# A change to a kernel

A Trainium2 kernel in raw Bass. Each change is traced through the code before it is run; then its result is given, and at the end why.

## The inputs

From the reference program:

~~~python
D_MODEL = 1024
BATCH = 1
SEQ = 512
DEPTH = 2
GRID_W = 64
CTX_LEN = 256
HEAD_DIM = 64
N_Q_HEADS = 8
N_KV_HEADS = 2
GQA_GROUP = N_Q_HEADS // N_KV_HEADS
ATTN_WIDTH = N_Q_HEADS * HEAD_DIM
KV_WIDTH = N_KV_HEADS * HEAD_DIM
CONV_GROUPS = 4
CONV_WIDTH = CONV_GROUPS * 64
CONV_K = 3
FOURIER_GROUPS = 4
FOURIER_GROUP_DIM = 64
FOURIER_WIDTH = FOURIER_GROUPS * FOURIER_GROUP_DIM
N_BRANCHES = 3
D_FF = 4 * D_MODEL
Q_BLOCK = 128
ROPE_THETA = 10000.0
ROPE_HALF = HEAD_DIM // 2
EPS = 1e-6
N_MOD = 6
OFF_B = 0
OFF_C = OFF_B + CONV_WIDTH
OFF_X = OFF_C + CONV_WIDTH
OFF_F = OFF_X + CONV_WIDTH
OFF_Q = OFF_F + FOURIER_WIDTH
OFF_K = OFF_Q + ATTN_WIDTH
OFF_V = OFF_K + KV_WIDTH
OFF_G = OFF_V + KV_WIDTH
IN_WIDTH = OFF_G + N_BRANCHES * D_MODEL
N_EVEN = (DEPTH + 1) // 2
N_ODD = DEPTH // 2
CONF_WIDTH = D_MODEL // 2
CONF_KERNEL = 31
LRU_WIDTH = D_MODEL // 2
LRU_HEADS = 8
LRU_HEAD_DIM = LRU_WIDTH // LRU_HEADS
LRU_CONV = 4
LRU_C = 8.0
AB_OUT = CONF_WIDTH + LRU_WIDTH
def setup_inputs(seed=0):
    out = dict(first_inputs(seed))
    for name, value in second_inputs(seed + 1).items():
        if name != "x":
            out[name + "_2"] = value
    return out
def setup_inputs(seed=0):
    import zlib
    import numpy as np
    out = dict(_drawn_inputs(seed))
    spreads = {}
    factors = {'ctx': 2.874,
     'g_q': 8.0,
     'g_k': 8.0,
     'conf_ln_b_2': 3.896,
     'lru_b_a_2': 22.341,
     'lru_b_x_2': 8.0}
    for name, (base, spread) in spreads.items():
        noise = np.random.default_rng([zlib.crc32(name.encode()), seed]).standard_normal(out[name].shape)
        drawn = base * np.exp(spread * noise) if base else spread * noise
        out[name] = __import__('jax').numpy.asarray(drawn.astype(out[name].dtype))
    for name, factor in factors.items():
        out[name] = (out[name] * factor).astype(out[name].dtype)
    return out
~~~

## The kernel

This version passes the check below. Parts that the changes do not touch are left out, as marked.

~~~python
from contextlib import ExitStack
import numpy as np
import concourse.bass as bass
from concourse import mybir
F32 = mybir.dt.float32
F32R = mybir.dt.float32r
ALU = mybir.AluOpType
ACT = mybir.ActivationFunctionType
AX_X = mybir.AxisListType.X
P = 128
D = 1024
KB = D // P
SEQ = 512
CTX = 256
DEPTH = 2
HEAD = 64
N_HEADS = 8
# ... lines 18 to 21 left out
R = 4
# ... lines 23 to 77 left out
    def add(kind, n, layer=0, stream="main"):
# ... lines 79 to 161 left out
        for first, n in FFN_GROUPS:
# ... lines 163 to 170 left out
    for kind, layer, stream, at in plan()[0]:
# ... lines 172 to 286 left out
class Counts:
    def __init__(self):
        self.n, self.i, self.per, self.at = {}, None, {}, {}
    def now(self, sem, more=0):
        n = self.n.get(id(sem), 0) + more
        if self.i is not None and id(sem) in self.per:
            return self.i * self.per[id(sem)] + n
        assert self.i is None or n - more == self.at.get(id(sem), 0), "a count that changes in a loop"
        return n
    def next(self, sem, n=1):
        self.n[id(sem)] = self.n.get(id(sem), 0) + n
        return self.now(sem)
# ... lines 299 to 307 left out
def build(nc, ws, vecs, mats, ropes, x_in, ctx_in, bv_in, out, upto=None):
# ... lines 309 to 312 left out
    with ExitStack() as stack:
        def sb(name, shape, dt=F32):
            return stack.enter_context(nc.sbuf_tensor(name, shape, dt))
        def sem(name):
            return stack.enter_context(nc.semaphore(name))
# ... lines 318 to 322 left out
        h_hi = sb("h_hi", [P, KB, SEQ], F32R)
        h_lo = sb("h_lo", [P, KB, SEQ], F32R)
        y_hi = sb("y_hi", [P, KB, SEQ], F32R)
        y_lo = sb("y_lo", [P, KB, SEQ], F32R)
# ... lines 327 to 337 left out
        small = sb("small", [P, 64])
# ... lines 339 to 348 left out
        bank = [stack.enter_context(nc.psum_tensor(f"bank{i}", [P, SEQ], F32)) for i in range(4, 8)]
        ring = stack.enter_context(nc.psum_tensor("ring", [P, R, SEQ], F32))
# ... lines 351 to 367 left out
        def head_out(h):
            return z[:, h // 2 + 4 * (h % 2), :]
        def v(name, i=0):
            return vec[:, VCOL[name][0] + i:VCOL[name][0] + i + 1]
# ... lines 372 to 379 left out
        tile_done = sem("tile_done")
# ... lines 381 to 384 left out
        root_ready = sem("root_ready")
        t_ready = sem("t_ready")
        hi_ready = sem("hi_ready")
        lo_ready = sem("lo_ready")
# ... lines 389 to 451 left out
        s_v_first = sem("first_values_ready")
        s_act = sem("activated")
        s_lam = sem("decay_ready")
        s_row = sem("gate_rows_ready")
        s_col = sem("gate_columns_ready")
        s_copied = sem("row_copied")
        s_gated = sem("numerator_gated")
        s_bc = sem("row_spread")
        s_diag = sem("diagonal_ready")
        s_thr = sem("threshold_ready")
        s_qk_hi = sem("qk_upper_ready")
        s_prod = sem("weights_ready")
        s_prod_hi = sem("weights_upper_ready")
        s_den = sem("denominator_ready")
        s_den_sq = sem("denominator_squared")
        s_total = sem("head_total_ready")
        s_acc = sem("squares_summed")
        s_rstd = sem("rstd_ready")
        s_rspread = sem("rstd_spread")
        s_first = sem("first_mod_weights_multiplied")
# ... lines 472 to 489 left out
        def first_row(i, half):
            return ring[0:2, 2 * i + half, :]
# ... lines 492 to 500 left out
        def summed(kind, layer, stream):
            return kind in ("roots", "norm2", "post_mix", "post_ffn") or (kind, layer) == ("pre_mix", 0)
        def first_roots(stream):
            return small[:, 56:60] if stream == "main" else small[:, 60:64]
# ... lines 505 to 512 left out
        def summed_at(kind, layer, stream):
            return 0 if (kind, layer, stream) == ("roots", 0, "ctx") else 2
        root_cols, rstd_cols = small[:, 48:52], small[:, 52:56]
# ... lines 516 to 524 left out
        class Fill:
            def __init__(self, layer, stream, first, shares):
# ... lines 527 to 550 left out
                total = sum(cost[kind] for kind, _ in self.tiles)
# ... lines 552 to 598 left out
        def square_at(k, first, last=None):
# ... lines 600 to 612 left out
        def grouped(eng, n, first, body, C, per=None, size=R):
# ... lines 614 to 677 left out
        def _(act):
            C = Counts()
            def split(c, off=0):
# ... lines 681 to 684 left out
                act.wait_ge(tile_done, off + (t + 1))
                nc.scalar.activation(w_hi[:, t % R, :], raw[:, t % R, :], ACT.Copy).then_inc(w_hi_ready, 1)
            def done(c, off=0):
                act.wait_ge(tile_done, off + (c + 1 + R))
# ... lines 689 to 698 left out
            def root(ps, T, count):
                nc.scalar.activation(scr[:, 2, :T], ps[:, :T], ACT.Sqrt, bias=eps[:, 0:1], scale=1.0 / count)\
                    .then_inc(root_ready, 1)
            def upper(n, src, dst, bias=None):
                for k in range(n):
                    act.wait_ge(t_ready, C.next(t_ready))
                    if bias is None:
                        nc.scalar.activation(dst(k), src(k), ACT.Copy).then_inc(hi_ready, 1)
                    else:
                        nc.scalar.activation(dst(k), src(k), ACT.Identity, bias=bias(k)).then_inc(hi_ready, 1)
            def column_roots(T, cols=root_cols):
                for tt in range(T // P):
                    nc.scalar.activation(cols[:, tt:tt + 1], bank[tt][:, 0:1], ACT.Sqrt, bias=eps[:, 0:1],
                                         scale=1.0 / D).then_inc(root_ready, 1)
            def root_table():
                nc.scalar.activation(unused_root[:, :], eps[:, 0:1], ACT.Sqrt)
# ... lines 715 to 726 left out
            def biased(c, off, o, func, column):
                nc.scalar.activation(o, ring[:, c % R, :], func, bias=column).then_inc(evac, 1)
# ... lines 729 to 731 left out
            def ab(first):
                def tile(n, o, func, bias, scale=1.0):
# ... lines 734 to 736 left out
                    nc.scalar.activation(o, ring[:, c % R, :], func, bias=bias, scale=scale).then_inc(post, 1)
                def recurrent_upper(b):
                    act.wait_ge(s_rec, b + 1)
                    nc.scalar.activation(y_hi[:, 4 + b, :], xv[:, b, :], ACT.Copy).then_inc(s_rec_hi, 1)
# ... lines 741 to 744 left out
                def conv_input_upper(b):
                    act.wait_ge(s_ci, b + 1)
                    nc.scalar.activation(cin_hi[:, b, PAD:], z[:, b, :], ACT.Copy).then_inc(s_ci_hi, 1)
                def lru_gates(c):
                    split(c)
                    for b in range(4):
# ... lines 751 to 755 left out
                        nc.scalar.activation(z[:, 8 + b, :], bank[i][:, :], ACT.Tanh, bias=half_ba[:, b:b + 1],
                                             scale=0.5).then_inc(s_gread, 1)
                        nc.scalar.activation(scr[:, b, :], bank[i + 1][:, :], ACT.Tanh, bias=half_bx[:, b:b + 1],
                                             scale=0.5).then_inc(s_gread, 1)
# ... lines 760 to 778 left out
                def drive_roots():
                    for b in range(4):
                        act.wait_ge(s_one_less, b + 1)
                        nc.scalar.activation(scr[:, b, :], scr[:, b, :], ACT.Sqrt, scale=-0.25).then_inc(s_drive, 1)
                def lru_upper(b):
                    act.wait_ge(s_lru, b + 1)
                    nc.scalar.activation(y_hi[:, 4 + b, :], xv[:, b, :], ACT.Copy).then_inc(s_lru_hi, 1)
# ... lines 786 to 835 left out
            def mix_out(layer, first):
                for u in range(KB):
# ... lines 838 to 843 left out
                    nc.scalar.activation(square_at(u, 0, KB - 1), ring[:, c % R, :], ACT.Square).then_inc(s_mix_sq, 1)
                    nc.scalar.activation(z[:, u, :], ring[:, c % R, :], ACT.Copy).then_inc(evac, 1)
                split(first + KB)
            def residual_parts(i, first, gain):
                begun(first)
                for k in range(KB):
                    act.wait_ge(s_x, C.next(s_x))
                    nc.scalar.activation(h_hi[:, k, :], x[:, k, :], ACT.Copy, scale=v(gain, k)).then_inc(hi_ready, 1)
# ... lines 852 to 854 left out
                for u in range(4):
# ... lines 856 to 858 left out
                    nc.scalar.activation(first_raw(u), ring[:, c % R, :], ACT.Copy).then_inc(post, 1)
                act.wait_ge(ss_ready, C.next(ss_ready))
                column_roots(SEQ)
            def ffn(layer, first):
# ... lines 863 to 866 left out
                nc.scalar.activation(h_rstd, bank[0][:, :], ACT.Copy).then_inc(s_h_rstd, 1)
# ... lines 868 to 881 left out
            def ml_in(first):
# ... lines 883 to 886 left out
                nc.scalar.activation(h_rstd, bank[0][:, :], ACT.Copy).then_inc(s_h_rstd, 1)
# ... lines 888 to 900 left out
                def parts(k):
                    upper(1, lambda _: renormed(k), lambda _: y_hi[:, k, :])
                biased(0)
                biased(1)
                act.wait_ge(act_own, C.now(act_own) - 1)
                step(nc.scalar.activation(rows[1], rows[0], ACT.Abs))
                step(nc.scalar.activation(rows[1], rows[1], ACT.Exp, scale=-1.0))
# ... lines 908 to 928 left out
                act.wait_ge(act_own, C.now(act_own))
# ... lines 930 to 932 left out
            def mlstm(first):
                prod0 = C.now(s_prod)
                def query_key_parts(h):
# ... lines 936 to 938 left out
                    for o, src, scale in ((kv[s, b, :], q, 1.0), (kv[other, b, :], q, 1.0),
                                          (kv[s, b + 2, :], k, HEAD ** -0.5), (kv[0:HEAD, b + 3, :], k, HEAD ** -0.5)):
                        nc.scalar.activation(o, src, ACT.Copy, scale=scale).then_inc(s_qk_hi, 1)
                def exponentials(h, n):
                    act.wait_ge(s_diag, C.next(s_diag))
                    j = n * P
                    a_col, e = small[:, n * 8 + h:n * 8 + h + 1], scr[:, n % 2, :]
# ... lines 946 to 949 left out
                def upper_part(n):
                    act.wait_ge(s_prod, C.next(s_prod))
                    k = C.now(s_prod) - prod0 - 1
                    if k >= 2:
                        act.wait_ge(s_pv, C.now(s_pv) + k - 1)
                    j = slice(n * P, SEQ)
                    nc.scalar.activation(kv[:, 8 + 2 * (k % 2), j], scr[:, 2 + k % 2, j], ACT.Copy).then_inc(s_prod_hi, 1)
                def numerator_square(h):
                    act.wait_ge(s_pv, C.now(s_pv) + 4 * (h + 1))
                    nc.scalar.activation(xv[:, h % 2, :], ring[:, 2, :], ACT.Square).then_inc(s_on, 1)
                def row_copy(h):
                    act.wait_ge(s_bc, C.next(s_bc))
# ... lines 962 to 967 stand in the diff
                        .then_inc(hi_ready, 1)
                def fill(h, n):
                    if h == 7 and n > 1:
                        return
                    t = 2 * h + n // 2
                    c = first + t
                    if n % 2 == 0:
# ... lines 975 to 977 left out
                    if t % 2 or h == 7:
                        nc.scalar.activation(z[:, 8 + h, :], fill_bank(h, 1), ACT.Tanh, bias=o_bias[:, h:h + 1],
                                             scale=0.5).then_inc(s_gate_read, 1)
# ... lines 981 to 990 left out
                for h in range(N_HEADS):
                    for n in range(4):
                        if n == 0 and h:
                            numerator_square(h - 1)
                        if n == 2 and h + 1 < N_HEADS:
# ... lines 996 to 998 left out
                            exponentials(h, n + 2)
                        elif h + 1 < N_HEADS:
                            exponentials(h + 1, n - 2)
                        if n == 0:
                            if h:
                                act.wait_ge(s_den, h)
                            nc.scalar.activation(thr_row, bank[3][HEAD:HEAD + 1, :], ACT.Exp).then_inc(s_thr, 1)
# ... lines 1006 to 1018 stand in the diff
                    root_table()
                begun(first)
                if (layer, stream, part) == (0, "ctx", 0):
                    act.wait_ge(s_first_shift, 1)
                if part == 0 and stream == "main":
                    act.dma_start(z[:, 14:16, :], ropes.rearrange("p (a t) -> p a t", a=2)).then_inc(s_rope, 16)
# ... lines 1025 to 1027 left out
                upper(KB, lambda k: scr[:, k % 4, :T], lambda k: h_hi[:, k, :T],
                      lambda k: mod[:, layer, part * KB + k, s:s + 1])
            def first_mod(first):
                def row(i):
                    act.wait_ge(s_first, KB * (2 - i))
                    nc.scalar.activation(first_rows(i)[:, 0, :], first_row(i, 0), ACT.Copy).then_inc(s_first_rows, 1)
# ... lines 1034 to 1036 left out
                root_table()
# ... lines 1038 to 1044 left out
            def x_roots():
                act.wait_ge(s_x_sum, 1)
                nc.scalar.activation(first_roots("main"), bank[3][:, 0:4], ACT.Sqrt, bias=eps[:, 0:1], scale=1.0 / D)\
                    .then_inc(s_x_root, 1)
            def v_tile(stream, c):
# ... lines 1050 to 1052 left out
                nc.scalar.activation(z[:, 13, :T], bank[2][:, :T], ACT.Copy).then_inc(evac, 1)
            def v_upper(stream):
# ... lines 1055 to 1057 left out
                nc.scalar.activation(v_hi[:, kt:kt + T // P, :, 0:HEAD].rearrange("p k g d -> p (k g) d"),
                                     bank[3][:, :T].rearrange("p (k d) -> p k d", d=HEAD),
                                     ACT.Copy).then_inc(hi_ready, 1)
            def head_tile(layer, stream, c, n, ss0):
# ... lines 1062 to 1067 left out
                nc.scalar.activation(scr[:, (2, 3, 1, 2, 3)[n], :T], ring[:, c % R, :T], ACT.Square).then_inc(sq_ready, 1)
                nc.scalar.activation(z[:, b, :T], ring[:, c % R, :T], ACT.Copy, scale=g).then_inc(evac, 1)
            def head_roots(n, T, ss0):
                act.wait_ge(ss_ready, ss0 + n + 1)
                w = 2 * (T // P)
                nc.scalar.activation(head_root(n, w), bank[0][:, 8 * n:8 * n + w], ACT.Sqrt, bias=eps[:, 0:1],
                                     scale=1.0 / HEAD).then_inc(root_ready, 1)
                act.wait_ge(s_head_rstd, C.next(s_head_rstd))
                nc.scalar.activation(scr[:, 0, :w * HEAD].rearrange("p (g d) -> p g d", d=HEAD),
                                     head_rstd(n, w).rearrange("p (g o) -> p g o", o=1).to_broadcast([P, w, HEAD]),
                                     ACT.Copy).then_inc(s_head_rows, 1)
            def front(layer, stream, first):
                T, nf = length(stream), mix_tiles(stream)
                def z_tile(c, block):
                    split(c)
                    done(c)
                    nc.scalar.activation(z[:, block, :T], ring[:, c % R, :T], ACT.Copy).then_inc(evac, 1)
# ... lines 1085 to 1088 left out
                ss0 = C.now(ss_ready)
# ... lines 1090 to 1093 left out
                for tt in range(T // P):
                    nc.scalar.activation(y_hi[:, 4 + tt, :], bank[tt][:, :], ACT.Copy).then_inc(hi_ready, 1)
# ... lines 1096 to 1099 left out
                for fb in range(2):
                    nc.scalar.activation(by_parity(y_hi[:, 2 + fb, :T]), halves(bank[fb][:, :T]), ACT.Copy)\
                        .then_inc(hi_ready, 1)
# ... lines 1103 to 1118 left out
            def attention(layer, stream, first):
# ... lines 1120 to 1123 left out
                def fill(i):
                    for t, k in fl.share(i):
# ... lines 1126 to 1130 left out
                        if kind == "gate":
# ... lines 1132 to 1136 left out
                            nc.scalar.activation(gate_out(n)[:, :T], fl.bank(fl.job[t])[:, :], ACT.Tanh,
                                                 scale=0.5)\
                                .then_inc(s_gate_read, 1)
                        elif kind == "mod" and n % 2:
                            done(c)
                            nc.scalar.activation(fl.rows(n // 2), fl.bank(fl.job[t])[0:4, 0:256],
                                                 ACT.Copy).then_inc(s_gate_read, 1)
                def unnormed(h):
# ... lines 1145 to 1147 left out
                    nc.scalar.activation(z[s, Z_Q + b, :T], ps[0:HEAD, :T], ACT.Copy).then_inc(s_on, 1)
                    nc.scalar.activation(scr[r:r + 1, 2 + h // 4, :T], ps[HEAD:HEAD + 1, :T], ACT.Copy)\
                        .then_inc(s_on, 1)
                def shift(h):
                    act.wait_ge(s_mrow, C.next(s_mrow))
                    act.wait_ge(s_q, C.next(s_q, 2))
                    nc.scalar.activation(y_lo[SHIFT:SHIFT + 1, 6 + h % 2, :T], bank[2 + h % 2][0:1, :T], ACT.Copy,
                                         scale=-1.0).then_inc(s_shift, 1)
# ... lines 1156 to 1218 left out
            def merge(layer, stream, first):
                T = length(stream)
                def gate(m):
# ... lines 1222 to 1224 left out
                    nc.scalar.activation(attn_gate(m)[:, :T], ring[:, c % R, :T], ACT.Tanh, scale=0.5).then_inc(evac, 1)
# ... lines 1226 to 1233 left out
                for j in range(4):
                    split(first + KB + j)
                    for m in (2 * j, 2 * j + 1):
                        act.wait_ge(t_ready, C.next(t_ready))
                        nc.scalar.activation(h_hi[:, m, :T], z[:, m, :T], ACT.Copy, scale=0.5).then_inc(hi_ready, 1)
            def ff(layer, stream, first):
                T = length(stream)
                def body(c, u, off):
# ... lines 1242 to 1246 left out
                    nc.scalar.activation(scr[:, u % 2, :T], ring[:, c % R, :T], ACT.Relu).then_inc(evac, 1)
# ... lines 1248 to 1256 left out
            def kv_norm1(first):
# ... lines 1258 to 1262 left out
                nc.scalar.activation(ctx_k_square, ring[:, first % R, :CTX], ACT.Square).then_inc(sq_ready, 1)
                nc.scalar.activation(z[:, CTX_K, :CTX], ring[:, first % R, :CTX], ACT.Copy, scale=v("gk1")).then_inc(evac, 1)
                norm(1, "main", first, 0)
                done(first + 1)
                nc.scalar.activation(z[:, 13, :CTX], ring[:, (first + 1) % R, :CTX], ACT.Copy).then_inc(evac, 1)
# ... lines 1268 to 1278 left out
            nc.scalar.activation(small[:, 4:8], small[:, 0:4], ACT.Exp, scale=-1.0).then_inc(s_lam, 1)
# ... lines 1280 to 1319 left out
        def _(pe):
            C = Counts()
            def three(o, a_hi, a_lo, b_hi, b_lo, start, stop):
                nc.tensor.matmul(o, a_hi, b_hi, start=start, stop=False)
                nc.tensor.matmul(o, a_hi, b_lo, start=False, stop=False)
                return nc.tensor.matmul(o, a_lo, b_hi, start=False, stop=stop)
            def ready(c, off=0):
                pe.wait_ge(w_ready, off + (c + 1))
                pe.wait_ge(post, off + (c + 1))
            def w(c, k, n=P):
                return w_hi[:, c % R, k * n:(k + 1) * n], w_lo[:, c % R, k * n:(k + 1) * n]
            def product(c, T, a_hi, a_lo, blocks=range(KB), o=None, last=True, first_k=0, before=None):
                o = ring[:, c % R, :T] if o is None else o
                for n, k in enumerate(blocks):
                    if before:
                        before(k)
                    m = three(o, *w(c, k), a_hi[:, k, :T], a_lo[:, k, :T], n == 0, n == len(blocks) - 1)
                if last:
                    m.then_inc(tile_done, 1)
# ... lines 1339 to 1670 left out
            def merge(stream, first):
# ... lines 1672 to 1679 left out
                for j in range(4):
                    c = first + KB + j
                    ready(c)
                    for i, o in enumerate((ring[:, c % R, :T], bank[j][:, :T])):
                        for k in range(4):
                            m = three(o, *w(c, 4 * i + k), y_hi[:, 4 + k, :T], y_lo[:, 4 + k, :T], k == 0, k == 3)
                        m.then_inc(tile_done if i else s_part, 1)
# ... lines 1687 to 1722 left out
            def plain(n, first, a_hi, a_lo, split_first=KB):
                k0 = C.now(lo_ready)
                C.next(lo_ready, split_first)
                def body(c, u, off):
                    ready(c, off)
                    product(c, SEQ, a_hi, a_lo, before=blocks_ready(k0) if u == 0 and split_first else None)
                grouped(pe, n, first, body, C)
            def ab(first):
# ... lines 1731 to 1740 left out
                for b in range(4):
# ... lines 1742 to 1746 left out
                    m.then_inc(s_gate if b < 3 else tile_done, 1)
# ... lines 1748 to 1750 left out
                for b in range(4):
                    pe.wait_ge(s_ci_lo, b + 1)
                    for n, back in enumerate(PE_TAPS):
# ... lines 1754 to 1759 left out
                        if j == 7:
                            m.then_inc(tile_done, 1)
# ... lines 1762 to 1766 left out
                def mixed(n, blocks):
# ... lines 1768 to 1772 left out
                    if k == 3:
                        m.then_inc(tile_done, 1)
# ... lines 1775 to 1823 left out
            def four_abreast(first):
                k0 = C.now(lo_ready)
                C.next(lo_ready, KB)
                def block(u, k):
                    c = first + u
                    m = three(ring[:, c % R, :], *w(c, k), h_hi[:, k, :], h_lo[:, k, :], k == 0, k == KB - 1)
                    if k == KB - 1:
                        m.then_inc(tile_done, 1)
# ... lines 1832 to 1841 left out
            def deferred_spread():
                pe.wait_ge(s_rstd, C.next(s_rstd))
# ... lines 1844 to 1874 left out
            def mlstm(first):
# ... lines 1876 to 1886 left out
                def fill(h, steps):
                    for s in steps:
# ... lines 1889 to 1900 left out
                        m = three(fill_bank(h, t % 2), *w(c, k), y_hi[:, k, :], y_lo[:, k, :], k == 0, k == 7)
                        if k == 7:
                            m.then_inc(tile_done, 1)
# ... lines 1904 to 1918 left out
                def score_t(h, n):
# ... lines 1920 to 1926 left out
                    keys, o = slice(n * P, (n + 1) * P), ring[:, k % 2, n * P:]
# ... lines 1928 to 1930 left out
                def values(h, n):
# ... lines 1932 to 1936 left out
                    if n == 0 and h:
                        pe.wait_ge(s_on, C.next(s_on))
                        pe.wait_ge(s_gated, h)
# ... lines 1940 to 1943 left out
                    three(ring[:, 2, j], h_hi[:, vb, vc], h_lo[:, vb, vc], kv[:, b, j], kv[:, b + 1, j], n == 0, n == 3)
# ... lines 1945 to 1947 left out
                def total(h):
                    pe.wait_ge(s_den_sq, h + 1)
                    for tt in range(4):
                        m = nc.tensor.matmul(bank[1][:, 4 * h + tt:4 * h + tt + 1],
                                             xv[:, h % 2, tt * P:(tt + 1) * P], ones[:, 0:1], start=True, stop=True)
                    m.then_inc(s_total, 1)
                st0, p0 = C.now(s_st), C.now(s_p)
# ... lines 1955 to 1957 left out
                for h in range(N_HEADS):
                    more = h + 1 < N_HEADS
                    for n in range(4):
# ... lines 1961 to 1966 left out
                        elif n < 2:
                            fill(h, (range(6), range(6, 8))[n])
                        if n == 1 and h:
                            total(h - 1)
                        if n == 3 and more:
                            v_turned(h + 1)
                        values(h, n)
# ... lines 1974 to 1994 stand in the diff
                    first_mod()
                elif kind == "x_roots":
                    x_sums()
                elif kind == "roots":
                    pe.wait_ge(root_ready, C.now(root_ready))
                    column_sums(length(stream), True, summed_at(kind, layer, stream))
                    C.next(root_ready, length(stream) // P)
                elif kind == "norm1" and (layer, stream) != (0, "ctx"):
                    spread_rstd(length(stream), bank[0])
                elif kind == "post_ffn":
                    last_norm(ring[:, 0, :] if layer else bank[0])
# ... lines 2006 to 2012 left out
                    kv_norm1(first)
                elif kind == "attn":
                    attention(layer, stream, first)
                elif kind == "merge":
                    merge(stream, first)
                elif kind == "w_o":
                    w_o(length(stream), first)
# ... lines 2020 to 2031 stand in the diff
                    ml_in(first)
                elif kind == "mlstm":
                    mlstm(first)
                elif kind == "ff":
                    ff(layer, stream, first)
        @block.vector
        def _(dve):
# ... lines 2039 to 2042 left out
            def issue(ins, sem=dve_own):
                ins.then_inc(sem, 1)
                return C.next(sem)
# ... lines 2046 to 2048 left out
            def done(c, off=0):
                dve.wait_ge(tile_done, off + (c + 1 + R))
            def f(ap):
                return ap.bitcast(F32)
# ... lines 2053 to 2059 left out
            def lower(n, src, dst, hi, bias=None, before=None):
                if before:
                    before(0)
                for k in range(n):
                    if before and k + 1 < n:
                        before(k + 1)
                    dve.wait_ge(hi_ready, C.next(hi_ready))
# ... lines 2067 to 2076 left out
            def column_rstd(T, kept=None):
                if kept is None:
                    dve.wait_ge(root_ready, C.next(root_ready, T // P))
                else:
                    if kept is first_main:
                        dve.wait_ge(s_x_root, 1)
                    dve.wait_ge(root_ready, C.now(root_ready))
                roots = root_cols if kept is None else kept
                nc.vector.reciprocal(rstd_cols[:, :T // P], roots[:, :T // P]).then_inc(s_rstd, 1)
                C.next(s_rstd)
# ... lines 2087 to 2095 left out
            def normed_parts(T, src, gain_of, shift_of=None, kept=None, shift_made=None):
                column_rstd(T, kept)
                l0 = C.now(lo_ready)
                for k in range(KB + 1):
                    if k < KB:
                        if k >= 4:
                            dve.wait_ge(lo_ready, l0 + k - 3)
                        nc.vector.scalar_tensor_tensor(scr[:, k % 4, :T], src[:, k, :T], gain_of(k), bank[0][:, :T],
                                                       ALU.mult, ALU.mult).then_inc(t_ready, 1)
                        C.next(t_ready)
                    if shift_made:
                        shift_made(k)
                    if k:
                        n = k - 1
                        dve.wait_ge(hi_ready, C.next(hi_ready))
                        nc.vector.scalar_tensor_tensor(h_lo[:, n, :T], scr[:, n % 4, :T], shift_of(n) if shift_of else 0.0,
                                                       f(h_hi[:, n, :T]), ALU.add, ALU.subtract).then_inc(lo_ready, 1)
                        C.next(lo_ready)
            def add_squares(src, T, start=False, at_block=2):
                total = scr[:, at_block, :T]
                if start:
                    step(nc.vector.tensor_tensor(total, src, src, ALU.mult))
# ... lines 2118 to 2157 left out
            def v_lower(stream):
                T = length(stream)
                kt = 0 if stream == "main" else SEQ // P
                dve.wait_ge(hi_ready, C.next(hi_ready))
# ... lines 2162 to 2165 left out
            def head_rstds(n, T):
                w = 2 * (T // P)
                dve.wait_ge(root_ready, C.next(root_ready))
                nc.vector.reciprocal(head_rstd(n, w), head_root(n, w)).then_inc(s_head_rstd, 1)
            def head_normed(n, T, main, block=None):
# ... lines 2171 to 2200 left out
            def front(layer, stream, first):
# ... lines 2202 to 2213 left out
                for tt in range(T // P):
                    dve.wait_ge(hi_ready, C.next(hi_ready))
# ... lines 2216 to 2223 left out
                for fb in range(2):
                    dve.wait_ge(hi_ready, C.next(hi_ready))
# ... lines 2226 to 2278 left out
            def attention(layer, stream, first):
# ... lines 2280 to 2320 left out
                def parts():
# ... lines 2322 to 2326 left out
                    nc.vector.tensor_tensor(y_lo[:, b, :T], src, f(y_hi[:, b, :T]), ALU.subtract).then_inc(s_p, 1)
# ... lines 2328 to 2436 left out
            def ff(layer, stream, first):
                T = length(stream)
                def mod_step(u):
                    for n in range(len(MOD_STEPS)):
                        if MOD_AT[n] == u:
# ... lines 2442 to 2448 left out
                            else:
                                dve.wait_ge(s_mod_read, n - 1 if i < 2 else n)
                                ins = nc.vector.scalar_tensor_tensor(o, mod_weights(tile), c_col, o, ALU.mult, ALU.add)
# ... lines 2452 to 2534 left out
            def ab(first):
                def lower_tile(n):
                    lower_w(first + n)
                def recurrent(b):
                    dve.wait_ge(post, first + b + 1 + R)
                    o = xv[:, b, :]
                    for back in range(4):
# ... lines 2542 to 2544 left out
                        else:
                            ins = nc.vector.scalar_tensor_tensor(o[:, back:], z[:, 8 + b, 0:SEQ - back], w_col,
# ... lines 2547 to 2564 left out
                def taps(b, start, stop):
                    o = z[:, 4 + b, :]
                    for n in range(start, stop):
# ... lines 2568 to 2572 left out
                        else:
                            dve.wait_ge(dve_own, written[b])
                            ins = nc.vector.scalar_tensor_tensor(o[:, back:], z[:, b, 0:SEQ - back], w_col, o[:, back:],
# ... lines 2576 to 2685 left out
                nc.vector.reciprocal(rstd_cols, root_cols).then_inc(s_ln_rstd, 1)
# ... lines 2687 to 2697 left out
            def residual_parts(i, first, mixed, gain):
                column_rstd(SEQ)
                for k in range(KB + 2):
# ... lines 2701 to 2703 left out
                    if 1 <= k <= KB:
                        dve.wait_ge(hi_ready, C.next(hi_ready))
                        nc.vector.scalar_tensor_tensor(h_lo[:, k - 1, :], x[:, k - 1, :], v(gain, k - 1),
                                                       f(h_hi[:, k - 1, :]), ALU.mult, ALU.subtract).then_inc(lo_ready, 1)
# ... lines 2708 to 2721 left out
            def ffn(layer, first):
# ... lines 2723 to 2726 left out
                dve.wait_ge(root_ready, C.next(root_ready, 4))
                nc.vector.reciprocal(rstd_cols[:, :], root_cols[:, :]).then_inc(s_rstd, 1)
# ... lines 2729 to 2767 left out
            def ml_in(first):
# ... lines 2769 to 2773 left out
                dve.wait_ge(root_ready, C.next(root_ready, 4))
                nc.vector.reciprocal(rstd_cols[:, :], root_cols[:, :]).then_inc(s_rstd, 1)
# ... lines 2776 to 2781 left out
                l0 = C.now(lo_ready)
# ... lines 2783 to 2785 left out
                def renorm(k):
                    if k >= 3:
                        dve.wait_ge(lo_ready, l0 + k - 2)
                    nc.vector.scalar_tensor_tensor(renormed(k), x[:, k, :], v("pre_mix1", k), h_rstd, ALU.mult, ALU.mult)\
                        .then_inc(t_ready, 1)
                    C.next(t_ready)
                def low(k):
                    dve.wait_ge(hi_ready, C.next(hi_ready))
# ... lines 2794 to 2834 left out
            def mlstm(first):
                dve.wait_ge(s_col, C.next(s_col))
                step(nc.vector.tensor_copy(small[:, 0:32], bank[0][:, 0:32]), s_col)
                prod0 = C.now(s_prod)
                def query_key_parts(h):
# ... lines 2840 to 2842 left out
                    issue(nc.vector.tensor_tensor(kv[0:HEAD, b + 1, :], z[s, h // 2, :], f(kv[s, b, :]), ALU.subtract), s_q)
                    issue(nc.vector.scalar_tensor_tensor(kv[other, b + 2, :], z[s, 4 + h // 2, :], HEAD ** -0.5,
                                                         f(kv[s, b + 2, :]), ALU.mult, ALU.subtract), s_q)
                def diagonal(h, n):
# ... lines 2847 to 2851 left out
                    issue(nc.vector.tensor_tensor(scr[:, n % 2, j], xv[:, h % 2, j], causal, ALU.add), s_diag)
                def weights(h, n):
# ... lines 2854 to 2859 left out
                    issue(nc.vector.tensor_tensor(scr[:, 2 + k % 2, j], ring[:, k % 2, j], scr[:, n % 2, j], ALU.mult),
                          s_prod)
                def lower_part(h, n):
# ... lines 2863 to 2865 left out
                    issue(nc.vector.tensor_tensor(kv[:, b + 1, j], scr[:, 2 + k % 2, j], f(kv[:, b, j]), ALU.subtract), s_p)
                def numerator(h):
                    dve.wait_ge(s_pv, C.next(s_pv, 4))
                    dve.wait_ge(s_thr, C.next(s_thr))
                    total = bank[3][one_row, :]
                    step(nc.vector.tensor_tensor(den_row, total, thr_row, ALU.max))
                    step(nc.vector.scalar_tensor_tensor(den_row, total, -1.0, den_row, ALU.mult, ALU.max), s_den)
                    dve.wait_ge(s_on, C.next(s_on))
                    dve.wait_ge(s_gate_read, gate0 + (2 * h + 2 if h < 7 else 15))
                    issue(nc.vector.scalar_tensor_tensor(head_out(h), z[:, 8 + h, :], 1.0, ring[:, 2, :],
                                                         ALU.add, ALU.mult), s_gated)
                def denominator(h):
                    step(nc.vector.scalar_tensor_tensor(den_row, den_row, float(P * EPS), den_row, ALU.mult, ALU.mult))
                    sq = xv[one_row, h % 2, :]
                    issue(nc.vector.tensor_tensor(sq, sq, den_row, ALU.add), s_den_sq)
                def v_lower(h):
                    dve.wait_ge(hi_ready, C.next(hi_ready))
                    issue(nc.vector.tensor_tensor(v_parts(h_lo, h), turned_bank(h).rearrange("p (t d) -> p t d", d=P),
                                                  f(v_parts(h_hi, h)), ALU.subtract), s_fill_read)
# ... lines 2885 to 2891 left out
                p0, gate0 = C.now(s_p), C.now(s_gate_read)
# ... lines 2893 to 2900 left out
                for k in range(4 * N_HEADS):
                    h, n = divmod(k, 4)
                    if k + 1 < 4 * N_HEADS:
                        weights((k + 1) // 4, (k + 1) % 4)
                    if n == 0 and h:
                        numerator(h - 1)
                    if k + 2 < 4 * N_HEADS:
                        diagonal((k + 2) // 4, (k + 2) % 4)
                    lower_part(h, n)
                    if n == 0 and h:
                        denominator(h - 1)
                    if n == 1 and h + 1 < N_HEADS:
# ... lines 2913 to 2937 stand in the diff
            step(nc.vector.memset(eps[:, :], EPS), consts)
            step(nc.vector.memset(f(k_one[HEAD:SHIFT, :, :]), 0.0))
            step(nc.vector.memset(f(k_one[SHIFT:SHIFT + 1, :, :]), 1.0))
            step(nc.vector.memset(f(v_hi[:, :, :, HEAD:P]), 1.0))
            step(nc.vector.memset(f(v_lo[:, :, :, HEAD:P]), 0.0))
            dve.wait_ge(s_silu, 1)
            c_in = c_act[:, :].rearrange("p (s k) -> p k s", s=2)
# ... lines 2945 to 2951 left out
            e_, r_, q_, a_ = (small[:, i:i + 4] for i in (4, 8, 12, 16))
            step(nc.vector.tensor_scalar(r_, e_, 2.0, None, ALU.add))
            step(nc.vector.reciprocal(r_, r_))
# ... lines 2955 to 2968 left out
            for kind, layer, stream, first in steps:
# ... lines 2970 to 2974 left out
                elif kind == "norm1" and (layer, stream) == (0, "ctx"):
                    dve.wait_ge(root_ready, C.next(root_ready, CTX // P))
                    norm(0, "ctx", 0)
                    step(nc.vector.tensor_copy(v_bias[:, :], bias_columns))
                elif kind == "roots":
                    C.next(root_ready, length(stream) // P)
# ... lines 2981 to 3028 left out
~~~

## The check

Each version is built for the chip and then run in the instruction-level simulator with its race detector on. The run must end, and the outputs must be finite and agree with the reference within bounds. A version can fail by a data race, a semaphore race, a deadlock, NaN or inf, wrong values, a read of memory that it has not written, or a refusal by the build. The simulator fills memory that was never written with NaN and refuses most reads of bytes that still belong to an earlier tile.

## Change 1, to the kernel above

~~~diff
--- before.py
+++ after.py
@@ -962,6 +962,10 @@
                     if h >= 2:
                         act.wait_ge(s_total, h - 1)
                     nc.scalar.activation(xv[:, h % 2, :], bank[0][:, :], ACT.Copy).then_inc(s_copied, 1)
+                def roots(a, b):
+                    act.wait_ge(s_total, b)
+                    nc.scalar.activation(small[:, 32 + 4 * a:32 + 4 * b], bank[1][:, 4 * a:4 * b], ACT.Sqrt, scale=4.0 / P)\
+                        .then_inc(root_ready, 1)
                 def v_upper(h):
                     act.wait_ge(s_turned, C.next(s_turned))
                     nc.scalar.activation(v_parts(h_hi, h), turned_bank(h).rearrange("p (t d) -> p t d", d=P), ACT.Copy)\
@@ -1006,13 +1010,13 @@
                         if n == 1 and h + 1 < N_HEADS:
                             query_key_parts(h + 1)
                         fill(h, n)
+                root_table()
+                roots(0, N_HEADS - 1)
                 numerator_square(N_HEADS - 1)
                 C.next(s_pv, 4 * N_HEADS)
-                root_table()
-                act.wait_ge(s_total, N_HEADS)
-                nc.scalar.activation(small[:, 32:64], bank[1][:, 0:32], ACT.Sqrt, scale=4.0 / P)\
-                    .then_inc(root_ready, 1)
-                upper(N_HEADS, head_out, lambda k: h_hi[:, k, :])
+                upper(2, head_out, lambda k: y_hi[:, k, :])
+                roots(N_HEADS - 1, N_HEADS)
+                upper(N_HEADS - 2, lambda k: head_out(k + 2), lambda k: y_hi[:, k + 2, :])
             def norm(layer, stream, first, part):
                 T, src, s = length(stream), x_of(stream), int(stream == "ctx")
                 if part:
@@ -1974,21 +1978,38 @@
                         if n == 0 and more:
                             spread(h + 1)
                 C.next(s_on)
-                total(N_HEADS - 1)
                 C.next(s_thr)
                 C.next(s_exp, 7 * N_HEADS)
-                C.next(root_ready)
+                C.next(root_ready, 2)
                 C.next(s_gate_read, 15)
                 C.next(s_fill_read, 8)
-                pe.wait_ge(s_rstd, C.next(s_rstd))
-                for h in range(N_HEADS):
-                    if h >= 4:
-                        pe.wait_ge(lo_ready, C.now(lo_ready) + h - 3)
+                def rstd_spread(h):
                     for tt in range(4):
-                        m = nc.tensor.matmul(bank[h % 4][:, tt * P:(tt + 1) * P],
+                        m = nc.tensor.matmul(bank[2 * (h % 2)][:, tt * P:(tt + 1) * P],
                                              small[:, 4 * h + tt:4 * h + tt + 1].to_broadcast([P, P]), ident,
                                              start=True, stop=True)
                     m.then_inc(s_rspread, 1)
+                t0, l0, c = C.now(t_ready), C.now(lo_ready), first + 15
+                C.next(t_ready, N_HEADS)
+                C.next(lo_ready, N_HEADS)
+                pe.wait_ge(s_rstd, C.next(s_rstd))
+                rstd_spread(0)
+                rstd_spread(1)
+                total(N_HEADS - 1)
+                for u in range(2):
+                    ready(c + u)
+                pe.wait_ge(s_gated, N_HEADS)
+                for k in range(KB):
+                    if k + 2 == N_HEADS - 1:
+                        pe.wait_ge(s_rstd, C.next(s_rstd))
+                    if k + 2 < N_HEADS:
+                        pe.wait_ge(t_ready, t0 + k + 1)
+                        rstd_spread(k + 2)
+                    pe.wait_ge(lo_ready, l0 + k + 1)
+                    for u in range(2):
+                        m = three(ring[:, (c + u) % R, :], *w(c + u, k), y_hi[:, k, :], y_lo[:, k, :], k == 0, k == KB - 1)
+                        if k == KB - 1:
+                            m.then_inc(tile_done, 1)
             pe.sem_inc(tile_done, FIRST + R)
             for kind, layer, stream, first in steps:
                 if kind == "mod":
@@ -2020,12 +2041,9 @@
                 elif kind == "ab":
                     ab(first)
                 elif kind == "mix_out":
-                    if layer:
-                        plain(8, first, h_hi, h_lo)
-                    else:
-                        for c in range(first + 4, first + KB):
-                            ready(c)
-                            product(c, SEQ, y_hi, y_lo)
+                    for c in range(first + (2 if layer else 4), first + KB):
+                        ready(c)
+                        product(c, SEQ, y_hi, y_lo)
                 elif kind == "ffn":
                     ffn(layer, first)
                 elif kind == "ml_in":
@@ -2913,25 +2931,29 @@
                         query_key_parts(h + 1)
                     fill(h, n)
                 numerator(N_HEADS - 1)
-                denominator(N_HEADS - 1)
                 dve.sem_inc(post, 15)
                 C.next(post, 15)
                 C.next(s_gate_read, 15)
-                dve.wait_ge(root_ready, C.next(root_ready))
-                issue(nc.vector.reciprocal(small[:, 0:32], small[:, 32:64]), s_rstd)
+                def rstds(a, b):
+                    dve.wait_ge(root_ready, C.next(root_ready))
+                    issue(nc.vector.reciprocal(small[:, 4 * a:4 * b], small[:, 32 + 4 * a:32 + 4 * b]), s_rstd)
+                rstds(0, N_HEADS - 1)
+                denominator(N_HEADS - 1)
                 for n in range(N_HEADS + 1):
                     if n < N_HEADS:
                         dve.wait_ge(s_rspread, C.next(s_rspread))
                         if n == 0:
                             dve.wait_ge(s_gated, N_HEADS)
                         o = head_out(n)
-                        nc.vector.scalar_tensor_tensor(o, o, v("head_g", n), bank[n % 4][:, :], ALU.mult, ALU.mult)\
+                        nc.vector.scalar_tensor_tensor(o, o, v("head_g", n), bank[2 * (n % 2)][:, :], ALU.mult, ALU.mult)\
                             .then_inc(t_ready, 1)
                         C.next(t_ready)
                     if n:
                         dve.wait_ge(hi_ready, C.next(hi_ready))
-                        issue(nc.vector.tensor_tensor(h_lo[:, n - 1, :], head_out(n - 1), f(h_hi[:, n - 1, :]),
+                        issue(nc.vector.tensor_tensor(y_lo[:, n - 1, :], head_out(n - 1), f(y_hi[:, n - 1, :]),
                                                       ALU.subtract), lo_ready)
+                    if n == 3:
+                        rstds(N_HEADS - 1, N_HEADS)
             dve.sem_inc(post, FIRST + R)
             C.next(post, FIRST + R)
             dve.sem_inc(w_ready, FIRST)
~~~

### Trace

1. The hunks, in order.
 - ACT `roots(a, b)`: waits `s_total`, reads `bank[1]` columns 4a:4b, writes `small[:, 32+4a:32+4b]`, increments `root_ready`.
 - ACT tail: `root_table`, `roots(0,7)`, `numerator_square(7)`, two uppers, `roots(7,8)`, six uppers. The destination moves from `h_hi` to `y_hi`.
 - PE tail: `total(7)` moves after two spreads, spreads use `bank[0]` and `bank[2]`, and tiles `first+15` and `first+16` are multiplied inside `mlstm`. It touches `t_ready`, `lo_ready`, `s_rstd`, `s_gated` and `tile_done`.
 - PE `mix_out`: starts at `first+2` for layer 1 and reads `y_hi/y_lo`.
 - DVE tail: `rstds` in two parts, `denominator(7)` later, bank alternation, and `y_lo` in place of `h_lo`.

2. `roots(0,7)`: could it read `bank[1]` while PE writes it? It waits `s_total` 7, which `total(6)` gives at h=7, n=1. The next printed writer, `total(7)`, stands after PE's first `s_rstd` wait. That increment comes from a DVE reciprocal behind `root_ready`, incremented by this activation itself. The access is ordered. `roots(7,8)` reads columns 28:32 after `s_total` 8, with no later `total`.

3. `small`: the first reciprocal reads 32:60 and writes 0:28. The second reads 60:64 and writes 28:32. PE spreads heads 0..6 from columns 0:28 after the first `s_rstd`, and head 7 from 28:32 after the second, because `k + 2 == 7` holds at k=5. Every column is written before its read. Scale `4.0 / P` and the element counts match the former single pair of instructions.

4. Does moving `roots(0,7)` ahead of `numerator_square(7)` make a cycle? ACT needs `s_total` 7, produced inside the PE loop. It then gives `root_ready`, and `numerator_square(7)` waits only `s_pv`. DVE `numerator(7)` waits `s_on`, then `rstds(0,7)` finds `root_ready`, then `denominator(7)` gives `s_den_sq` 8. PE spreads 0 and 1 and performs `total(7)`. No cycle exists here.

5. Old readers of `bank[0]` and `bank[2]`: `row_copy(7)` reads bank 0. PE waits `s_rstd`, while DVE has passed `numerator(7)` with `s_gate_read` at `gate0 + 15`, so the fifteen gate reads are complete. The final query row was also consumed before the last weights. The exact mapping of `fill_bank` and `turned_bank` is left out, but their reads end before that point.

6. Ring slots for tiles `first+15` and `first+16`: `ring[:, 2]` was read by ACT `numerator_square(7)` and by DVE `numerator(7)`. The latter waits `s_on` before issuing `s_gated`. PE waits `s_gated` 8, covering both reads. Slots 0 and 1 were read by `weights`, whose completed results fed the values and so `s_pv`. Two consecutive tile numbers modulo 4 use two distinct banks, so each tile's start flag clears only its own bank, as the Trainium skill's PSUM page states for trn2. Accumulating them alternately is sound.

7. `ready(c + 1)`: can it wait for something ACT or DVE does only in `mix_out`? For `post`, the base is FIRST+R, and `dve.sem_inc(post, 15)` makes it reach `first + 15 + 4` in tile numbering. `ready(first+16)` needs `first + 17`, so it is satisfied. For `w_ready`, `split` computes a hidden lookahead tile in lines 681 to 684. If it did not reach two tiles ahead, ACT would sit in `upper` and the weights would never arrive. The printed `mixed` and `four_abreast` process several later tiles together, which is compatible with a long lookahead. The deciding lines are left out; no shortage is shown.

8. Spread reuse: head k+2 writes `bank[2 * (k % 2)]`. Could DVE still read head k there? The guard is `pe.wait_ge(t_ready, t0 + k + 1)`. At k=0 it waits for head 0 before overwriting bank 0. At k=1, head 1 releases bank 2. At k=5, head 5 releases bank 2 for head 7. The indexing is correct provided that `t0` equals the physical count.

9. `t0` comes from PE's own `C`. The removed PE block counted `root_ready`, `s_rstd` and others but shows no `C.next(t_ready, ...)`, and it used `lo_ready` for bank reuse. Is the local count current on entering `mlstm`? If PE never counted earlier norms, `t0` would be too low and head 2's spread would race head 0's read of bank 0. The remaining PE functions are largely left out, including counts at the end of earlier phases. The old omission would be harmless if this was the last phase where PE cared. The printed lines do not establish a stale count, but this is the largest exposure.

10. `lo_ready` has visible continuity. Formerly `plain` called `C.next(lo_ready, 8)` after `mlstm`; now `mlstm` calls it and the replacement product does not. `l0 + k + 1` covers exactly parts 0..k. The other six tiles run after all eight waits.

11. Progress by hand: k=0 releases spread 2 and waits low part 0. DVE reaches n=1, having spreads 0 and 1, and ACT has completed upper 0. At k=1 spread 3 is issued and low 1 follows. At k=2 spread 4 is issued; ACT runs `roots(7,8)` behind the already issued `total(7)`, then upper 2. DVE at n=3 completes low 2 and calls `rstds(7,8)`. PE at k=5 has the second `s_rstd`, issues spread 7, and later k=6 and k=7 need no new spreads. The sequence finishes.

12. Does the `y` destination overwrite live gate inputs? The last fill matmul reads `y_hi/y_lo`, and its Tanh increments `s_gate_read` 15. DVE waits for that before `t_ready`, which releases the first ACT write. `y_lo` is later still. The parts are plain ACT and DVE SBUF writes already legal for those tensors. The Trainium skill's VectorE page warns that the pipeline drain does not make a same-engine read safe, but `y_lo` is read on PE behind its semaphore.

13. `tile_done`: at k=7, tile `first+15` increments before tile `first+16`. `mix_out` then begins at two and produces six more increments. The ACT and DVE consumers retain their eight-tile count. z blocks overwritten by `mix_out` were last read by DVE before `lo_ready` 8, which precedes the final matmuls.

14. Forecast: the visible data flow, values and semaphore cycle hold together. The riskiest new access is the spread into bank 0 or 2, closed by the `t_ready` wait if PE's count is complete. A stale count would show first as a data race; insufficient weight lookahead would deadlock. Neither is demonstrated, so a pass is favoured with substantial doubt.

Verdict before the run: it passes the check (chance of passing: 60 in 100).

### Result

The version failed with a data race.

~~~text
PsumBankConflict: PSUM bank conflict (core 0): PE WRITE(bank4) and the earlier DVE READ(bank4) both use PSUM bank 0, partitions 0-31, and nothing orders them: the earlier instruction is DVE instruction #2621 and engine PE is only synchronized with DVE instructions through #2620.
Prior Instruction I-25003 : DVE TensorScalarPtr wait:S[numerator_gated]>=8 out=[dt.float32@z_set:[[8192, 128], [1, 512]]] in=[dt.float32@z_set:[[8192, 128], [1, 512]], dt.float32@vec_set+425:[[433, 128], [1, 1]], dt.float32@bank4_set:[[512, 128], [1, 512]]] op0=AluOpType.mult reverse0=False op1=AluOpType.mult reverse1=False apply_transpose=False is_tensor_scalar_addr=False is_scalar_tensor_tensor=True is_tensor_tensor_scan=False negate_second_output=False  update:S[t_ready]++1
Current Instruction I-17318 :  PE Matmult wait:S[t_ready]>=1 out=[dt.float32@bank4_set:[[512, 128], [1, 128]]] in=[dt.float32@mat_set+128:[[640, 128], [1, 128]], dt.float32@small_set+8:[[64, 128], [0, 128]]] start_tensor_calc=True stop_tensor_calc=True tile_size=(128, 128) tile_position=(0, 0) 
~~~

## Trying a fix

Step 9 named this exposure: `wait:S[t_ready]>=1` shows `t0` is 0 on PE, so head 2's spread into `bank4` races the head-0 DVE read, #2621, which raises `t_ready`. PE keeps a valid `lo_ready` count; part k's increment follows head k's bank read through ACT, so it can guard reuse.

~~~diff
--- before.py
+++ after.py
@@ -1990,6 +1990,5 @@
                                              start=True, stop=True)
                     m.then_inc(s_rspread, 1)
-                t0, l0, c = C.now(t_ready), C.now(lo_ready), first + 15
-                C.next(t_ready, N_HEADS)
+                l0, c = C.now(lo_ready), first + 15
                 C.next(lo_ready, N_HEADS)
                 pe.wait_ge(s_rstd, C.next(s_rstd))
@@ -2004,5 +2003,5 @@
                         pe.wait_ge(s_rstd, C.next(s_rstd))
                     if k + 2 < N_HEADS:
-                        pe.wait_ge(t_ready, t0 + k + 1)
+                        pe.wait_ge(lo_ready, l0 + k + 1)
                         rstd_spread(k + 2)
                     pe.wait_ge(lo_ready, l0 + k + 1)
~~~

Head k's bank read precedes `t_ready`, ACT's upper part and then low part k, so `lo_ready` at `l0 + k + 1` orders the next spread. No cycle arises: DVE issues low part k at n = k + 1 and needs spread k + 2 only afterwards. The second `rstds` follows low part 2, before PE needs it at k = 5. The left-out weight lookahead for `first + 16` remains the main risk of a deadlock. Chance of passing: 80 in 100.

The patched version passed the check.

The run confirms that PE's `lo_ready` target orders the bank reuse and that tile `first + 16` gets its weights; the patched version was not run on a chip. It cures the fault with more order than needed: spread `k + 2` now waits for low part k too, and so gives up overlapping head k's split. Counting `t_ready` on PE through the earlier phases would keep that overlap.

## Why change 1 failed

A wait on a running count must start from the semaphore's real value; the code and the message give this rule. Before the change, the tail of PE's `mlstm` reused a bank for a later head's spread only behind `lo_ready`, which PE counted. A chip could be harmed: after `total(7)` the spread may write while DVE reads, and the Trainium skill's PSUM page says that such a pair on one bank and quadrant raises `PSUM_COLLISION` and mostly returns wrong data.

The trace in hindsight. Step 9 asked the right question, "Is the local count current on entering `mlstm`?", and then let it go with "The printed lines do not establish a stale count". Step 8 had rested on the same condition, and step 14 turned it into a favoured pass.

The printed code leaned strongly the other way. In the old tail DVE called `C.next(t_ready)` for every head and ACT's `upper` did so too, yet PE's matching block counted `root_ready`, `s_rstd`, `s_gate_read` and `s_fill_read` and never `t_ready`. By contrast PE kept `lo_ready` in `plain` and `four_abreast`.

The second worry, weight lookahead in step 7, is not a fault seen in any run: the patched version keeps the same `ready(c + u)` waits and finished in the simulator. The bank alternation of step 8 stands. The progress order of step 11 changes in one point: spread `k + 2` now follows low part k.

To carry over. When a change makes an engine wait on a running-count semaphore it did not use before, check that this engine's own counter includes every earlier increment. The increments that its old block skipped counting, while the other engines counted them, are the evidence to look for.
